# A change to a kernel

A Trainium2 kernel in raw Bass. Each change is traced through the code before it is run; then its result is given, and at the end why.

## The inputs

From the reference program:

~~~python
D_MODEL = 1024
BATCH = 1
SEQ = 512
DEPTH = 1
CHUNK = 64
MIX_WIDTH = D_MODEL
POOL_WIDTH = MIX_WIDTH // 2
POOL_WINDOWS = (2, 4, 8, 16)
POOL_GROUPS = len(POOL_WINDOWS)
POOL_GROUP_DIM = POOL_WIDTH // POOL_GROUPS
ATTN_WIDTH = MIX_WIDTH - POOL_WIDTH
HEAD_DIM = 64
N_Q_HEADS = ATTN_WIDTH // HEAD_DIM
N_KV_HEADS = 2
GQA_GROUP = N_Q_HEADS // N_KV_HEADS
KV_WIDTH = N_KV_HEADS * HEAD_DIM
WINDOW = 128
WINDOW_CHUNKS = max(1, int(round(WINDOW / CHUNK)))
IN_WIDTH = POOL_WIDTH + ATTN_WIDTH + 2 * KV_WIDTH
PEER_HEADS = 8
PEER_NKEYS = 128
PEER_EXPERTS = PEER_NKEYS * PEER_NKEYS
PEER_TOPK = 16
PEER_QDIM = 256
PEER_HALF = PEER_QDIM // 2
PEER_TOKEN_BLOCK = 128
PLE_DIM = 256
LN_EPS = 1e-5
DEEPNORM_ALPHA = (2.0 * DEPTH) ** 0.25
DEEPNORM_BETA = (8.0 * DEPTH) ** -0.25
kernel_name = "hybrid_pool_swa_peer_deepnorm"
_drawn_inputs = setup_inputs
def setup_inputs(seed: int = 0) -> dict:
    key = jax.random.key(seed)
    ks = jax.random.split(key, 24)
    f32 = jnp.float32
    D = D_MODEL
    nrm = lambda k, shape, sc: jax.random.normal(k, shape, f32) * sc
    return {
        "x": nrm(ks[0], (BATCH, SEQ, D), 1.0),
        "p": nrm(ks[1], (DEPTH, BATCH, SEQ, PLE_DIM), 1.0),
        "ln_in_g": 1.0 + nrm(ks[2], (D,), 0.02),
        "ln_in_b": nrm(ks[3], (D,), 0.02),
        "w_in": nrm(ks[4], (DEPTH, D, IN_WIDTH), D ** -0.5),
        "pool_w": nrm(ks[5], (DEPTH, POOL_GROUPS, POOL_GROUP_DIM, POOL_GROUP_DIM), POOL_GROUP_DIM ** -0.5),
        "pool_scale": 1.0 + nrm(ks[6], (DEPTH, POOL_WIDTH), 0.02),
        "attn_sinks": nrm(ks[7], (DEPTH, N_Q_HEADS), 0.5),
        "w_o": nrm(ks[8], (DEPTH, MIX_WIDTH, D), MIX_WIDTH ** -0.5 * DEEPNORM_BETA),
        "ln1_g": 1.0 + nrm(ks[9], (DEPTH, D), 0.02),
        "ln1_b": nrm(ks[10], (DEPTH, D), 0.02),
        "peer_wq": nrm(ks[11], (DEPTH, D, PEER_HEADS * PEER_QDIM), D ** -0.5),
        "peer_subkeys": nrm(ks[12], (DEPTH, PEER_HEADS, 2, PEER_NKEYS, PEER_HALF), PEER_HALF ** -0.5),
        "peer_u": nrm(ks[13], (DEPTH, PEER_EXPERTS, D), D ** -0.5),
        "peer_v": nrm(ks[14], (DEPTH, PEER_EXPERTS, D), DEEPNORM_BETA),
        "ple_w": nrm(ks[15], (DEPTH, PLE_DIM, D), PLE_DIM ** -0.5 * DEEPNORM_BETA),
        "ple_gate_w": nrm(ks[16], (DEPTH, D, D), D ** -0.5),
        "ple_gate_b": nrm(ks[17], (DEPTH, D), 0.01),
        "ln2_g": 1.0 + nrm(ks[18], (DEPTH, D), 0.02),
        "ln2_b": nrm(ks[19], (DEPTH, D), 0.02),
    }
def setup_inputs(seed=0):
    import zlib
    import numpy as np
    out = dict(_drawn_inputs(seed))
    spreads = {}
    factors = {'pool_scale': 2.742,
     'attn_sinks': 18.644,
     'ple_gate_b': 57.938,
     'ln2_g': 8.472,
     'ln2_b': 8.285}
    for name, (base, spread) in spreads.items():
        noise = np.random.default_rng([zlib.crc32(name.encode()), seed]).standard_normal(out[name].shape)
        drawn = base * np.exp(spread * noise) if base else spread * noise
        out[name] = __import__('jax').numpy.asarray(drawn.astype(out[name].dtype))
    for name, factor in factors.items():
        out[name] = (out[name] * factor).astype(out[name].dtype)
    return out
~~~

## The kernel

This version passes the check below. Parts that the changes do not touch are left out, as marked.

~~~python
from contextlib import ExitStack
import numpy as np
import concourse.bass as bass
from concourse import mybir
F32 = mybir.dt.float32
F16 = mybir.dt.float16
U32 = mybir.dt.uint32
ALU = mybir.AluOpType
ACT = mybir.ActivationFunctionType
AX = mybir.AxisListType
P = 128
D = 1024
T = 512
TT = T // P
ND = TT - 1
TD = ND * P
KD = D // P
HALF = 512
CHUNK = 64
HD = 64
NCH = T // CHUNK
PAIRS = 4
GROUPS = 4
WINDOWS = (2, 4, 8, 16)
PAD = 16
HEADS = 8
K = 16
NKEY = 128
N_IN, N_O, N_Q, N_G, N_U = 10, 8, 16, 8, 128
COLUMNS = ("k", "v", "q0", "q1", "u0", "q2", "u1", "q3", "u2", "u3")
IN_SBUF = {name: i + 1 for i, name in enumerate(COLUMNS)}
T_IN = 0
T_O = T_IN + N_IN
T_Q = T_O + N_O
T_G = T_Q + N_Q
T_U = T_G + N_G
AREA = 21500
RING = 4
SPLIT_AHEAD = 2
LOAD_AHEAD = 6
S_ACT = 16.0
S_W = 256.0
S_V = 16.0
S_G = 64.0
ALPHA = 2.0 ** 0.25
EPS = 1e-5
NEG = -1e30
LOWEST = -3.0e38
U_TOPK = 24
U_SOFTMAX = 8
U_GATES = TD // 8
POOL_FIRST, POOL_TILES = T_Q + SPLIT_AHEAD, N_Q + N_G + U_TOPK + U_SOFTMAX
U_EARLY = U_TOPK + U_SOFTMAX + U_GATES
N_BOTH = N_U - U_EARLY
T_BOTH = T_U + U_EARLY
T_LATE = T_BOTH + 2 * N_BOTH
N_LATE = U_EARLY
T_ALL = T_LATE + N_LATE
KEPT = 8
STORED = (N_LATE - KEPT) // 4
EIGHTS = N_BOTH // 8
TOK = 32
GCH = TD // TOK
HK = HEADS * K
ROW_RING = 4
EIGHT_DOTS = (20, 20, 20, 20)
EIGHT_SUMS = (24, 24)
assert U_GATES + sum(EIGHT_DOTS) == HK and sum(EIGHT_SUMS) + N_LATE == HK
assert len(EIGHT_DOTS) + len(EIGHT_SUMS) == EIGHTS and N_LATE % 8 == 0
BATCH = 16
VG = 4
FINAL_ORDER = (ND, *range(ND))
POOL_ADDS = ((0, 2), (0, 1, 2), (0, 1, 2))
def norm_order(stage):
    return FINAL_ORDER if stage == 2 else range(TT)
def turn_bank(stage, i):
    return i % 4 if stage else i
def norm_batch(stage, i):
    return 0 if stage == 0 else 1 + TT * (stage - 1) + i
class Tile:
    def __init__(self, c, k=0, it=0):
        self.c, self.k, self.it = c, k, it
        self.n = c + k * it if k else c
        self.slot = c % RING
        self.round = c // RING + (k // RING) * it if k else c // RING
    def plus(self, d):
        return Tile(self.c + d, self.k, self.it)
    @property
    def scale(self):
        is_v = self.c >= T_LATE - 2 or T_BOTH + 3 <= self.c and (self.c - T_BOTH) % 2 == 1
        return S_V if is_v else S_W
class Tally:
    def __init__(self, eng, sem):
        self.eng, self.sem, self.count, self.turns = eng, sem, 0, 0
    def mark(self, instruction):
        instruction.then_inc(self.sem, 1)
        self.count += 1
    def settle(self):
        self.eng.wait_ge(self.sem, self.turns + self.count)
    def link(self, instruction):
        self.mark(instruction)
        self.settle()
def at_least(eng, sem, value):
    if isinstance(value, int) and value <= 0:
        return
    eng.wait_ge(sem, value)
def layer(nc, tiles, u_rows, v_rows, x, ple_in, ple_w, norms, gate_b, small, pool_w, subkeys, alibi, ident, iota_oh, iota_k,
          out):
    gelu_dram = nc.dram_tensor("gelu_scratch", [STORED, P, VG, TD], F32, kind="Internal").ap()
    gates_dram = nc.dram_tensor("gates_scratch", [GCH, P, P, TOK], F32, kind="Internal").ap()
    with ExitStack() as ctx:
        def sb(name, shape, dt=F32):
            return ctx.enter_context(nc.sbuf_tensor(name, shape, dt))
        def sem(name):
            return ctx.enter_context(nc.semaphore(name))
        bank = ctx.enter_context(nc.psum_tensor("bank", [P, 8, HALF], F32))
        raw = sb("raw", [P, RING, D])
        cut = sb("cut", [P, RING, 2, D], F16)
        hn = sb("hn", [P, TT, D])
        hT = sb("hT", [P, 2, KD, T], F16)
        norm_rows = sb("norm_rows", [P, 2, D])
# ... lines 122 to 125 left out
        variance = sb("variance", [P, TT])
        std = sb("std", [P, TT])
        rstd = sb("rstd", [P, TT])
        newton = sb("newton", [P, TT])
        shift = sb("shift", [P, TT])
        pool_scale_s = sb("pool_scale_s", [P, GROUPS])
        small_sb = sb("small_sb", [P, 8 + GROUPS + GROUPS * PAD])
        sink = small_sb[:, 0:8]
        pool_scale = small_sb[:, 8:8 + GROUPS]
        inv_count = small_sb[:, 8 + GROUPS:].rearrange("p (g t) -> p g t", g=GROUPS)
        ident_sb = sb("ident_sb", [P, P])
        iota_oh_sb = sb("iota_oh_sb", [P, NKEY], F16)
        iota_k_sb = sb("iota_k_sb", [P, K * K], F16)
        area = sb("area", [P, AREA])
        taken = [0]
        def part(shape, dt=F32):
            size = int(np.prod(shape)) * (2 if dt == F16 else 4) // 4
            a = area[:, taken[0]:taken[0] + size]
            taken[0] += size
            assert taken[0] <= AREA, taken
            if dt != F32:
                a = a.bitcast(dt)
            names = "abcd"[:len(shape)]
            if len(shape) > 1:
                a = a.rearrange(f"p ({' '.join(names)}) -> p {' '.join(names)}",
                                **{c: s for c, s in zip(names, shape)})
            return a
# ... lines 153 to 191 left out
        staged = part([2, 4, BATCH, 2], F16)
        gelu_out = sb("gelu_out", [P, VG, TD])
        ple_gate = sb("ple_gate", [P, 8, HALF])
        ple_in_sb = gelu_out[:, :, :].rearrange("p s t -> p (s t)")[:, 0:2 * T].rearrange("p (k t) -> p k t", k=2)
        ple_w_sb = ple_gate[:, 0:4, :].rearrange("p (k a) n -> p k (a n)", k=2)
        ple_sb = sb("ple_sb", [P, 8, HALF])
        onehot = ple_gate[:, :, :].rearrange("p a b -> p (a b)").bitcast(F16).rearrange(
            "p (s t n) -> p s t n", s=4, t=BATCH)
        sparse_sum = ple_gate[:, 2 * ND:, :].rearrange("p a n -> p (a n)")
        expert_rows = ple_sb[:, :, :].rearrange("p (s a) n -> p s (a n)", s=ROW_RING)
        expert_f = sb("expert_f", [P, HK])
        expert_id = sb("expert_id", [P, HK], U32)
        dots_now = sb("dots_now", [P, 24])
# ... lines 205 to 212 left out
        assert taken[0] <= picks_at
        taken[0] = 0
        gelu_in = part([2, VG, TD])
        gates_in = part([2, GCH, VG, TOK])
        weight = part([RING, TD])
        weight_cut = part([RING, 2, TD], F16)
        ident_in, consts_in, tables_in, ple_loaded, subkeys_in, norms_in = (sem(n) for n in (
            "ident_in", "consts_in", "tables_in", "ple_loaded", "subkeys_in", "norms_in"))
        x_in = [sem(f"x_in{t}") for t in range(TT)]
        tile_in = [sem(f"tile_in{s}") for s in range(RING)]
        hi_cut, lo_cut, tile_used = sem("hi_cut"), sem("lo_cut"), sem("tile_used")
        raw_scaled = sem("raw_scaled")
        columns_out = sem("columns_out")
        stats_done, rstd_done, norm_done = sem("stats_done"), sem("rstd_done"), sem("norm_done")
        shift_done, centred, rows_scaled = sem("shift_done"), sem("centred"), sem("rows_scaled")
        turned, turned_hi, turned_lo = sem("turned"), sem("turned_hi"), sem("turned_lo")
        pads_zero, v_turned, v_band_done = sem("pads_zero"), sem("v_turned"), sem("v_band_done")
        s_done, s_out, max_done, exp_done, probs_done = (sem(n) for n in (
            "s_done", "s_out", "max_done", "exp_done", "probs_done"))
        probs_turned, probs_T_done, pv_done, o_hi, o_lo = (sem(n) for n in (
            "probs_turned", "probs_T_done", "pv_done", "o_hi", "o_lo"))
        pool_d_done, pool_prod, pool_own, scale_done, y_hi, y_lo = (sem(n) for n in (
            "pool_d_done", "pool_prod", "pool_own", "scale_done", "y_hi", "y_lo"))
# ... lines 236 to 257 left out
        def _(sp):
            def load(t):
                at_least(sp, lo_cut, t.plus(1 - RING).n)
                src = tiles[t.n] if isinstance(t.n, int) else tiles[bass.ds(t.n, 1)].rearrange("a p n -> (a p) n")
                sp.dma_start(raw[:, t.slot, :], src).then_inc(tile_in[t.slot], 16)
            def store_gelu(group, slot, expert):
                sp.wait_ge(columns_out, N_IN + N_Q + 1 + expert)
                dst = gelu_dram[group, :, slot, :] if isinstance(group, int) else \
                    gelu_dram[bass.ds(group, 1), :, slot, :].rearrange("a p t -> (a p) t")
                sp.dma_start(dst, gelu_out[:, slot, :]).then_inc(gelu_stored[slot], 16)
            def load_gates(group, first, parity):
                at_least(sp, weight_done, VG * (group - 1))
                sp.dma_start(gates_in[:, parity],
                             gates_dram[:, :, bass.ds(first, VG), :].rearrange("c p e t -> p c e t")
                             ).then_inc(gates_loaded[parity], 16)
            def load_gelu(group, parity):
                src = gelu_dram[group] if isinstance(group, int) else \
                    gelu_dram[bass.ds(group, 1)].rearrange("a p e t -> (a p) e t")
                sp.dma_start(gelu_in[:, parity], src).then_inc(gelu_loaded[parity], 16)
            def load_norms(stage):
                at_least(sp, norm_done, TT * stage)
                sp.dma_start(norm_rows[:], norms[stage].partition_broadcast(P)).then_inc(norms_in, 16)
            for t in range(TT):
                sp.dma_start(hn[:, t, :], x[t * P:(t + 1) * P, :]).then_inc(x_in[t], 16)
            load_norms(0)
            sp.dma_start(ident_sb[:], ident).then_inc(ident_in, 16)
            load(Tile(0))
            load(Tile(1))
            load(Tile(2))
            sp.dma_start(alibi_sb, alibi).then_inc(consts_in, 16)
            sp.dma_start(small_sb[:], small).then_inc(consts_in, 16)
            sp.dma_start(pool_w_sb, pool_w).then_inc(consts_in, 16)
            load(Tile(3))
            sp.dma_start(ple_in_sb, ple_in).then_inc(ple_loaded, 16)
            sp.dma_start(ple_w_sb, ple_w).then_inc(ple_loaded, 16)
            sp.dma_start(iota_oh_sb[:], iota_oh).then_inc(tables_in, 16)
            sp.dma_start(iota_k_sb[:], iota_k).then_inc(tables_in, 16)
            sp.dma_start(gate_b_row[:], gate_b.partition_broadcast(P)).then_inc(tables_in, 16)
            load_norms(1)
            for n in range(4, T_Q + RING):
                load(Tile(n))
            sp.wait_ge(resid_done, 8)
            sp.dma_start(subkeys_sb, subkeys).then_inc(subkeys_in, 16)
            for n in range(T_Q + RING, T_Q + LOAD_AHEAD):
                load(Tile(n))
            load_norms(2)
            for n in range(T_Q, T_U):
# ... lines 305 to 371 left out
            for i, t in enumerate(FINAL_ORDER):
                sp.wait_ge(final_done, i + 1)
                sp.dma_start(out[t * P:(t + 1) * P, :], hn[:, t, :]).then_inc(stored, 16)
            sp.wait_ge(stored, 16 * TT)
        @block.gpsimd
        def _(pool):
            own = Tally(pool, pool_own)
            def add_b(stage):
                for i in POOL_ADDS[stage]:
                    pool.wait_ge(rows_scaled, TT * stage + i + 1)
                    done, before = (final_done, 0) if stage == 2 else (norm_done, TT * stage)
                    at_least(pool, done, before + i)
                    rows_t = hn[:, norm_order(stage)[i], :]
                    nc.gpsimd.tensor_tensor(rows_t, rows_t, norm_rows[:, 1, :], ALU.add).then_inc(done, 1)
            add_b(0)
            pool.wait_ge(pads_zero, 3)
            pool.wait_ge(consts_in, 16 * 3)
            for g in range(GROUPS):
                pool.wait_ge(columns_out, IN_SBUF[f"u{g}"])
                u = pool_u[:, g, :]
                cur, start, step, bufs = u, 0, 1, [pool_a, pool_b]
                while step < WINDOWS[g]:
                    start += step
# ... lines 395 to 404 left out
                nc.gpsimd.tensor_tensor(pool_d[:, g, :], pool_d[:, g, :], u[:, PAD:],
                                        ALU.subtract).then_inc(pool_d_done, 1)
            add_b(1)
            pool.wait_ge(lo_cut, POOL_FIRST)
            with pool.Fori(0, POOL_TILES // 4) as it:
                for j in range(4):
                    t = Tile(POOL_FIRST + j, 4, it)
                    pool.wait_ge(hi_cut, t.n + 1)
                    pool.wait_ge(tile_used, t.n - RING + 1)
                    nc.gpsimd.tensor_tensor(cut[:, t.slot, 1, :], raw[:, t.slot, :], cut[:, t.slot, 0, :],
                                            ALU.subtract).then_inc(lo_cut, 1)
            pool.wait_ge(ids_done, 1)
            pool.wait_ge(ple_added, ND)
            pool.wait_ge(gated, TT)
            for kind, table in ((0, u_rows), (1, v_rows)):
# ... lines 420 to 427 left out
        def _(pe):
            def ple_products(first):
                for b in (first, first + 1):
                    at_least(pe, ple_out, b - 1)
                    for k in range(2):
                        mm = nc.tensor.matmul(bank[:, 4 + b % 2, :], ple_in_sb[:, k, (b // 2) * P:(b // 2 + 1) * P],
                                              ple_w_sb[:, k, (b % 2) * HALF:(b % 2 + 1) * HALF],
                                              start=(k == 0), stop=(k == 1))
                    mm.then_inc(ple_prod, 1)
            def turn(stage, mine=range(2 * TT)):
                for i in mine:
                    t, kh = i // 2, i % 2
                    pe.wait_ge(norm_done, TT * stage + t + 1)
                    if stage:
                        pe.wait_ge(turned_hi, KD * stage + i - 3)
                        pe.wait_ge(turned_lo, KD * stage + i - 3)
                    for k in range(4):
                        last = nc.tensor.transpose(bank[:, turn_bank(stage, i), k * P:(k + 1) * P],
                                                   hn[:, t, (4 * kh + k) * P:(4 * kh + k + 1) * P], ident_sb[:])
                    last.then_inc(turned, 1)
            def columns(t, index, parity, width=T, first_bank=4):
                pe.wait_ge(lo_cut, t.n + 1)
                at_least(pe, columns_out, index - 1)
                for k in range(KD):
                    w = [cut[:, t.slot, part_, k * P:(k + 1) * P] for part_ in range(2)]
                    dst = bank[:, first_bank + parity, 0:width]
                    nc.tensor.matmul(dst, w[0], hT[:, 0, k, 0:width], start=(k == 0), stop=False)
                    nc.tensor.matmul(dst, w[0], hT[:, 1, k, 0:width], start=False, stop=False)
                    last = nc.tensor.matmul(dst, w[1], hT[:, 0, k, 0:width], start=False, stop=(k == KD - 1))
                last.then_inc(tile_used, 1)
            def tokens(t, lhs, first, last_tile, count=None, token_tiles=TT):
                pe.wait_ge(lo_cut, t.n + 1)
# ... lines 460 to 484 left out
            def values():
                pe.wait_ge(columns_out, 2)
                for c in range(NCH):
                    last = nc.tensor.transpose(bank[:, 6 + c // 4, (c % 4) * P:(c % 4 + 1) * P],
                                               vT[:, c * CHUNK:c * CHUNK + P], ident_sb[:])
                last.then_inc(v_turned, 1)
            def attn_scores(m):
                j, kv = m // 2, m % 2
                pe.wait_ge(columns_out, IN_SBUF[f"q{j}"])
                at_least(pe, s_out, m - 1)
                r = slice(kv * HD, (kv + 1) * HD)
                for c in range(NCH):
                    last = nc.tensor.matmul(
                        bank[(c % 2) * CHUNK:(c % 2 + 1) * CHUNK, m % 2, (c // 2) * P:(c // 2 + 1) * P],
                        qT[r, j, c * CHUNK:(c + 1) * CHUNK], kT[r, c * CHUNK:c * CHUNK + P],
                        start=True, stop=True, skip_group_check=True)
                last.then_inc(s_done, 1)
            def turn_probs(m, pooled=0):
                pe.wait_ge(probs_done, m + 1)
                at_least(pe, probs_T_done, m - 1)
                at_least(pe, y_lo, pooled)
                for t in range(TT):
                    last = nc.tensor.transpose(bank[:, 2 + m % 2, t * P:(t + 1) * P], probs[:, m % 2, t, :],
                                               ident_sb[:])
                last.then_inc(probs_turned, 1)
            def attend(m):
                j, kv = m // 2, m % 2
# ... lines 512 to 515 left out
                for c in range(NCH):
                    last = nc.tensor.matmul(bank[r, 6 + j % 2, c * CHUNK:(c + 1) * CHUNK], v_band[:, c, r],
                                            probs_T[:, m % 2, c * CHUNK:(c + 1) * CHUNK],
                                            start=True, stop=True, skip_group_check=True)
                last.then_inc(pv_done, 1)
            def pool_product(g, turned_m):
                pe.wait_ge(pool_d_done, g + 1)
                pe.wait_ge(probs_T_done, turned_m)
                at_least(pe, y_lo, g - 1)
                nc.tensor.matmul(bank[:, 2 + g % 2, :], pool_w_sb[:, g, :], pool_d[:, g, :],
                                 start=True, stop=True).then_inc(pool_prod, 1)
            pe.wait_ge(ident_in, 16)
            turn(0)
            pe.wait_ge(turned_lo, KD)
            pe.wait_ge(pads_zero, 3)
            pe.wait_ge(consts_in, 16 * 3)
            for n in range(3):
                columns(Tile(n), n, n % 2)
            values()
            attn_scores(0)
            columns(Tile(3), 3, 1)
            attn_scores(1)
            columns(Tile(4), 4, 0)
# ... lines 539 to 599 left out
            def retrieve(it):
                for j in range(4):
                    columns(Tile(T_Q + j, 4, it), N_IN + 4 * it + j, j % 2)
                    if j:
                        key_scores(4 * it + j - 1, j - 1, N_IN + 4 * it + j - 1)
                key_scores(4 * it + 3, 3, N_IN + 4 * it + 3)
# ... lines 606 to 639 left out
            def build_gates(it):
                for s in range(2):
                    for j in range(4):
                        c = U_TOPK + U_SOFTMAX + 4 * s + j
                        columns(Tile(T_U + c, 8, it), u_index + c + 8 * it, j % 2, TD, 6)
                        if j % 2:
                            gate_products(4 * it + 2 * s + j // 2, j // 2)
# ... lines 647 to 669 left out
            def late(e):
                fixed = isinstance(e, int)
                for v in range(8 - RING if fixed else 8):
                    t = Tile(T_LATE + 8 * e + v) if fixed else Tile(T_LATE + v, 8, e)
                    pe.wait_ge(weight_lo, N_BOTH + 8 * e + v + 1)
                    tokens(t, lambda a, v=v: weight_cut[:, v % RING, a, :], False, False, None, ND)
# ... lines 676 to 681 left out
        def _(act):
            def split_hi(t):
                act.wait_ge(tile_in[t.slot], 16 * (t.round + 1))
                at_least(act, tile_used, t.n - RING + 1)
                nc.scalar.activation(cut[:, t.slot, 0, :], raw[:, t.slot, :], ACT.Copy,
                                     scale=t.scale).then_inc(hi_cut, 1)
            def scale_and_split_hi(t):
                act.wait_ge(tile_in[t.slot], 16 * (t.round + 1))
                nc.scalar.activation(raw[:, t.slot, :], raw[:, t.slot, :], ACT.Copy,
                                     scale=S_W).then_inc(raw_scaled, 1)
                act.wait_ge(raw_scaled, t.n - POOL_FIRST + 1)
                act.wait_ge(tile_used, t.n - RING + 1)
                nc.scalar.activation(cut[:, t.slot, 0, :], raw[:, t.slot, :], ACT.Copy).then_inc(hi_cut, 1)
            def take_ple(first):
                for b in (first, first + 1):
                    act.wait_ge(ple_prod, b + 1)
                    nc.scalar.activation(ple_sb[:, b, :], bank[:, 4 + b % 2, :], ACT.Copy).then_inc(ple_out, 1)
            def turn_hi(stage, mine=range(2 * TT)):
                for i in mine:
                    t, kh = i // 2, i % 2
                    act.wait_ge(turned, KD * stage + i + 1)
                    nc.scalar.activation(hT[:, 0, 4 * kh:4 * kh + 4, t * P:(t + 1) * P],
                                         bank[:, turn_bank(stage, i), :].rearrange("p (k t) -> p k t", k=4), ACT.Copy,
                                         scale=S_ACT).then_inc(turned_hi, 1)
            def take(n, dst):
                act.wait_ge(tile_used, n + 1)
                nc.scalar.activation(dst, bank[:, 4 + n % 2, :], ACT.Copy,
                                     scale=1 / (S_W * S_ACT)).then_inc(columns_out, 1)
            def exponentials(m):
                act.wait_ge(max_done, m + 1)
                for t in range(TT):
                    nc.scalar.activation(probs[:, m % 2, t, :], probs[:, m % 2, t, :], ACT.Exp,
                                         bias=neg_max[:, m % 2, t:t + 1],
                                         accum_out=row_sum[:, m % 2, t:t + 1])
                nc.scalar.activation(sink_exp[:, m % 2, :], neg_max[:, m % 2, :], ACT.Exp,
                                     bias=sink[:, m:m + 1]).then_inc(exp_done, 1)
            def take_probs_T(m):
                act.wait_ge(probs_turned, m + 1)
                at_least(act, pv_done, m - 1)
                nc.scalar.activation(probs_T[:, m % 2, :], bank[:, 2 + m % 2, :], ACT.Copy).then_inc(probs_T_done, 1)
            def take_o(j):
                act.wait_ge(pv_done, 2 * j + 2)
                nc.scalar.activation(mixT[:, 0, j, :], bank[:, 6 + j % 2, :], ACT.Copy,
                                     scale=S_ACT).then_inc(o_hi, 1)
            def roots(stage, i=None):
                order = norm_order(stage)
                mine = range(TT) if i is None else (i,)
                cols = slice(0, TT) if i is None else slice(order[i], order[i] + 1)
                n = norm_batch(stage, i)
                act.wait_ge(stats_done, n + 1)
                nc.scalar.activation(std[:, cols], variance[:, cols], ACT.Sqrt).then_inc(rstd_done, 1)
                act.wait_ge(shift_done, n + 1)
                for m in mine:
                    t = order[m]
                    nc.scalar.activation(hn[:, t, :], hn[:, t, :], ACT.Identity, bias=shift[:, t:t + 1],
                                         scale=rstd[:, t:t + 1]).then_inc(centred, 1)
            def take_y(g):
                act.wait_ge(pool_prod, g + 1)
                act.wait_ge(scale_done, 1)
                nc.scalar.activation(mixT[:, 0, PAIRS + g, :], bank[:, 2 + g % 2, :], ACT.Copy,
                                     scale=pool_scale_s[:, g:g + 1]).then_inc(y_hi, 1)
            roots(0)
            split_hi(Tile(0))
            split_hi(Tile(1))
            turn_hi(0)
            act.wait_ge(pads_zero, 3)
            act.wait_ge(consts_in, 16 * 3)
            split_hi(Tile(2))
            take(0, kT[:, CHUNK:])
            split_hi(Tile(3))
            take(1, vT[:, CHUNK:])
            split_hi(Tile(4))
            take(2, qT[:, 0, :])
            act.wait_ge(v_turned, 1)
            for c in range(2):
                nc.scalar.activation(v_band[:, 4 * c:4 * c + 4, :],
                                     bank[:, 6 + c, :].rearrange("p (a b) -> p a b", a=4),
                                     ACT.Copy).then_inc(v_band_done, 1)
            split_hi(Tile(5))
            exponentials(0)
# ... lines 762 to 813 left out
            def take_scores(hp, j):
                act.wait_ge(scores_done, hp + 1)
                dst = scores[:, hp, :] if isinstance(hp, int) else \
                    scores[:, bass.ds(hp, 1), :].rearrange("p a n -> p (a n)")
                nc.scalar.activation(dst, bank[:, 6 + j % 2, :], ACT.Copy).then_inc(scores_out, 1)
# ... lines 819 to 897 left out
            def weight_high(i, slot, last_use):
                act.wait_ge(weight_done, i + 1)
                if last_use is not None:
                    act.wait_ge(tile_used, last_use + 1)
                nc.scalar.activation(weight_cut[:, slot, 0, :], weight[:, slot, :], ACT.Copy).then_inc(weight_hi, 1)
# ... lines 903 to 906 left out
            def v_tile(i):
                if isinstance(i, int) and i >= N_BOTH - 2:
                    return T_LATE + i - N_BOTH
                return T_BOTH + 3 + 2 * i
# ... lines 911 to 934 left out
            def late(e):
                fixed = isinstance(e, int)
                for v in range(8):
                    t = Tile(T_LATE + 8 * e + v) if fixed else Tile(T_LATE + v, 8, e)
                    if not fixed or t.n + SPLIT_AHEAD < T_ALL:
                        split_hi(t.plus(SPLIT_AHEAD))
                        weight_high(N_BOTH + 8 * e + v + 2, (v + 2) % RING, T_LATE + 8 * e + v + 2 - RING)
# ... lines 942 to 947 left out
        def _(dve):
            own = Tally(dve, dve_own)
            def split_lo(t):
                dve.wait_ge(hi_cut, t.n + 1)
                at_least(dve, tile_used, t.n - RING + 1)
                nc.vector.scalar_tensor_tensor(out=cut[:, t.slot, 1, :], in0=raw[:, t.slot, :], scalar=t.scale,
                                               in1=cut[:, t.slot, 0, :], op0=ALU.mult,
                                               op1=ALU.subtract).then_inc(lo_cut, 1)
            def turn_lo(stage):
                for i in range(2 * TT):
                    t, kh = i // 2, i % 2
                    dve.wait_ge(turned_hi, KD * stage + i + 1)
                    nc.vector.scalar_tensor_tensor(
                        out=hT[:, 1, 4 * kh:4 * kh + 4, t * P:(t + 1) * P],
                        in0=bank[:, turn_bank(stage, i), :].rearrange("p (k t) -> p k t", k=4), scalar=S_ACT,
                        in1=hT[:, 0, 4 * kh:4 * kh + 4, t * P:(t + 1) * P], op0=ALU.mult,
                        op1=ALU.subtract).then_inc(turned_lo, 1)
            def layer_norm(stage, i):
                t = norm_order(stage)[i]
                dve.wait_ge(centred, TT * stage + i + 1)
                dve.wait_ge(norms_in, 16 * (stage + 1))
                nc.vector.tensor_tensor(hn[:, t, :], hn[:, t, :], norm_rows[:, 0, :],
                                        ALU.mult).then_inc(rows_scaled, 1)
            def add_b(stage, i):
                t = norm_order(stage)[i]
                dve.wait_ge(rows_scaled, TT * stage + i + 1)
                done, before = (final_done, 0) if stage == 2 else (norm_done, TT * stage)
                at_least(dve, done, before + i)
                nc.vector.tensor_tensor(hn[:, t, :], hn[:, t, :], norm_rows[:, 1, :], ALU.add).then_inc(done, 1)
            def row_stats(t):
                for h in range(2):
                    own.mark(nc.vector.bn_stats(stats[:, t, 6 * h:6 * h + 6], hn[:, t, h * HALF:(h + 1) * HALF]))
            def row_moments(stage, eps, i=None):
                mine = range(TT) if i is None else (norm_order(stage)[i],)
                cols = slice(mine[0], mine[-1] + 1)
                own.settle()
                for t in mine:
                    own.mark(nc.vector.bn_aggr(moments[:, t, :], stats[:, t, :]))
                own.settle()
                nc.vector.tensor_scalar(variance[:, cols], moments[:, cols, 1], eps, None,
                                        ALU.add).then_inc(stats_done, 1)
                dve.wait_ge(rstd_done, norm_batch(stage, i) + 1)
                r, n = rstd[:, cols], newton[:, cols]
                own.link(nc.vector.reciprocal(r, std[:, cols]))
                own.link(nc.vector.tensor_tensor(n, r, r, ALU.mult))
                own.link(nc.vector.tensor_tensor(n, n, variance[:, cols], ALU.mult))
                own.link(nc.vector.tensor_scalar(n, n, -0.5, 1.5, ALU.mult, ALU.add))
                own.link(nc.vector.tensor_tensor(r, r, n, ALU.mult))
                nc.vector.scalar_tensor_tensor(out=shift[:, cols], in0=moments[:, cols, 0], scalar=-1.0, in1=r,
                                               op0=ALU.mult, op1=ALU.mult).then_inc(shift_done, 1)
# ... lines 998 to 1010 left out
            def normalise(m):
                dve.wait_ge(exp_done, m + 1)
                own.link(nc.vector.tensor_tensor(denom[:, m % 2, :], row_sum[:, m % 2, :], sink_exp[:, m % 2, :],
                                                 ALU.add))
                own.link(nc.vector.reciprocal(inv_den[:, m % 2, :], denom[:, m % 2, :]))
                nc.vector.tensor_tensor(probs[:, m % 2], probs[:, m % 2],
                                        inv_den[:, m % 2, :].unsqueeze(2).to_broadcast([P, TT, P]),
                                        ALU.mult).then_inc(probs_done, 1)
            def take_o(j):
                dve.wait_ge(o_hi, j + 1)
                nc.vector.scalar_tensor_tensor(out=mixT[:, 1, j, :], in0=bank[:, 6 + j % 2, :], scalar=S_ACT,
                                               in1=mixT[:, 0, j, :], op0=ALU.mult,
                                               op1=ALU.subtract).then_inc(o_lo, 1)
            def take_y(g):
                dve.wait_ge(y_hi, g + 1)
                nc.vector.scalar_tensor_tensor(out=mixT[:, 1, PAIRS + g, :], in0=bank[:, 2 + g % 2, :],
                                               scalar=pool_scale_s[:, g:g + 1], in1=mixT[:, 0, PAIRS + g, :],
                                               op0=ALU.mult, op1=ALU.subtract).then_inc(y_lo, 1)
            nc.vector.memset(kT[:, 0:CHUNK], 0.0).then_inc(pads_zero, 1)
            nc.vector.memset(vT[:, 0:CHUNK], 0.0).then_inc(pads_zero, 1)
            nc.vector.memset(pool_u[:, :, 0:PAD], 0.0).then_inc(pads_zero, 1)
            dve.wait_ge(pads_zero, 3)
            for t in range(TT):
                dve.wait_ge(x_in[t], 16)
                row_stats(t)
            row_moments(0, EPS)
            for i in range(TT):
                layer_norm(0, i)
            for i in (1, 3):
                add_b(0, i)
            split_lo(Tile(0))
            split_lo(Tile(1))
            turn_lo(0)
            split_lo(Tile(2))
            dve.wait_ge(consts_in, 16 * 3)
            nc.vector.tensor_scalar(pool_scale_s[:], pool_scale, S_ACT, None, ALU.mult).then_inc(scale_done, 1)
            dve.wait_ge(scale_done, 1)
            split_lo(Tile(3))
            split_lo(Tile(4))
            mask_and_max(0)
            split_lo(Tile(5))
# ... lines 1052 to 1083 left out
                split_lo(Tile(n))
            for t in range(TT):
                if t < TT - 1:
                    dve.wait_ge(mix_done, t + 1)
                else:
                    dve.wait_ge(tile_used, T_Q)
                for h in range(2):
                    rows_b = hn[:, t, h * HALF:(h + 1) * HALF]
                    nc.vector.scalar_tensor_tensor(out=rows_b, in0=bank[:, 2 * t + h, :],
                                                   scalar=1 / (S_W * S_ACT * ALPHA), in1=rows_b, op0=ALU.mult,
                                                   op1=ALU.add).then_inc(resid_done, 1)
                dve.wait_ge(resid_done, 2 * t + 2)
                row_stats(t)
# ... lines 1097 to 1102 left out
            for n in range(T_Q, T_Q + SPLIT_AHEAD):
                split_lo(Tile(n))
            def top16(values, index, source, spare):
                rows_n = source.shape[1]
                def settle():
                    own.settle()
                    own.mark(nc.vector.memset(word[:], 0.0))
# ... lines 1110 to 1156 left out
            def top_k(head):
                dve.wait_ge(scores_out, 2 * head + 2)
                top16(top_v.rearrange("p s t k -> p (s t) k"), top_i.rearrange("p s t k -> p (s t) k"),
                      scores[:, 2 * head:2 * head + 2, :].rearrange("p s (t n) -> p (s t) n", t=TT), replaced)
                add_sides()
                top16(sum_v, sum_i, sums, sums_rep)
                pick(head)
            GATES_OWN = 25
# ... lines 1165 to 1174 left out
            def add_gate_b(tt):
                dve.wait_ge(gate_lin, 2 * tt + 2)
                gate_t = ple_gate[:, 2 * tt:2 * tt + 2, :].rearrange("p a n -> p (a n)")
                nc.vector.tensor_tensor(gate_t, gate_t, gate_b_row[:], ALU.add).then_inc(gate_biased, 1)
# ... lines 1179 to 1206 left out
            def dot(j, g_round):
                dve.wait_ge(rows_in[j % ROW_RING], 16 * (g_round + 1))
                own.settle()
                own.mark(nc.vector.memset(word[:], 0.0))
                slot = expert_rows[:, j % ROW_RING, :]
                nc.vector.tensor_tensor_reduce(slot, slot, hn[:, ND, :], 1.0, 0.0, ALU.mult, ALU.add,
                                               dots_now[:, j:j + 1]).then_inc(rows_used, 1)
            def keep_dots(first, count):
                dve.wait_ge(rows_used, first + count)
                own.link(nc.vector.tensor_copy(dots[:, bass.ds(first, count)], dots_now[:, 0:count]))
# ... lines 1217 to 1246 left out
            def build_gates_loop(it):
                own.turns, own.count = GATES_OWN * (it - 1), before
                build_gates(it, False)
                keep_dots(8 * it, 8)
                assert own.count - before == GATES_OWN, own.count - before
# ... lines 1252 to 1254 left out
            def make_weight(i, slot, parity, rounds, values, ready, target):
                dve.wait_ge(gates_loaded[parity], 16 * (rounds + 1))
                dve.wait_ge(ready, target)
                at_least(dve, weight_lo, i - RING + 1)
                nc.vector.tensor_tensor(
                    weight[:, slot, :].rearrange("p (c t) -> p c t", t=TOK),
                    values.rearrange("p (c t) -> p c t", t=TOK),
                    gates_in[:, parity, :, slot, :], ALU.mult).then_inc(weight_done, 1)
            def make_both(e, q):
                i = 8 * e + q
                make_weight(i, q % RING, (q // 4) % 2, e + q // 8, gelu_out[:, q % VG, :], columns_out,
                            N_IN + N_Q + U_EARLY + i + 1)
# ... lines 1267 to 1274 left out
            def weight_low(i, slot):
                dve.wait_ge(weight_hi, i + 1)
                nc.vector.tensor_tensor(weight_cut[:, slot, 1, :], weight[:, slot, :], weight_cut[:, slot, 0, :],
                                        ALU.subtract).then_inc(weight_lo, 1)
            def weights_now(first, count):
                dve.wait_ge(rows_used, HK + first)
                own.link(nc.vector.tensor_copy(sparse_w_now[:, 0:count], sparse_w[:, bass.ds(first, count)]))
            def add_row(j, a, a_round):
                dve.wait_ge(rows_in[j % ROW_RING], 16 * (HK // ROW_RING + a_round + 1))
                dve.wait_ge(rows_used, HK + a)
                nc.vector.scalar_tensor_tensor(out=sparse_sum, in0=expert_rows[:, j % ROW_RING, :],
                                               scalar=sparse_w_now[:, j:j + 1], in1=sparse_sum,
                                               op0=ALU.mult, op1=ALU.add).then_inc(rows_used, 1)
# ... lines 1288 to 1321 left out
            def both_dots(e, first, count):
                both(e, lambda j: dot(j, first // ROW_RING + j // ROW_RING), count)
                keep_dots(first, count)
            def both_sums(e, first, count):
                weights_now(first, count)
                both(e, lambda j: add_row(j, first + j, first // ROW_RING + j // ROW_RING), count)
# ... lines 1328 to 1387 left out
def _tables():
# ... lines 1389 to 1392 left out
    alibi = np.tile(-slopes[None, :, None] * dist[:, None, :], (2, 1, 1)).astype(np.float32)
    counts = np.stack([1.0 / np.minimum(np.arange(1, PAD + 1), w) for w in WINDOWS]).astype(np.float32)
    counts = np.broadcast_to(counts.reshape(1, -1), (P, GROUPS * PAD))
    onehot = np.broadcast_to(np.arange(NKEY, dtype=np.float16)[None, :], (P, NKEY))
    keys = np.broadcast_to(np.repeat(np.arange(K, dtype=np.float16), K)[None, :], (P, K * K))
    return alibi, counts, np.eye(P, dtype=np.float32), onehot, keys
def kernel(x, p, ln_in_g, ln_in_b, w_in, pool_w, pool_scale, attn_sinks, w_o, ln1_g, ln1_b, peer_wq,
# ... lines 1400 to 1402 left out
    alibi, counts, ident, onehot, keys = _tables()
# ... lines 1404 to 1419 left out
    turns = np.stack([u[U_EARLY + 2:], v[U_EARLY:-2]], axis=1).reshape(-1, P, D)
    tiles = np.concatenate([by_columns(w_in, N_IN), by_rows(w_o), by_columns(a(peer_wq)[0], N_Q),
                            by_rows(a(ple_gate_w)[0]), u[:U_EARLY + 2], turns, v[-2:], v[:U_EARLY]])
    order = [m // 2 + 4 * (m % 2) for m in range(8)]
    small = np.concatenate([
        np.broadcast_to(a(attn_sinks)[0][order][None, :], (P, 8)),
        a(pool_scale)[0].reshape(GROUPS, P).T, counts], axis=1)
    arrays = {
        "tiles": c(tiles),
        "u_rows": c(a(peer_u)[0]),
        "v_rows": c(a(peer_v)[0]),
        "x": c(a(x).reshape(T, D)),
        "ple_in": c(a(p).reshape(T, 2, P).transpose(2, 1, 0)),
# ... lines 1433 to 1445 left out
    args = [nc.dram_tensor(f"{n}_dram", v_.shape, mybir.dt.from_np(v_.dtype), kind="ExternalInput").ap()
            for n, v_ in arrays.items()]
    out = nc.dram_tensor("out_dram", [T, D], F32, kind="ExternalOutput").ap()
# ... lines 1449 to 1452 left out
~~~

## The check

Each version is built for the chip and then run in the instruction-level simulator with its race detector on. The run must end, and the outputs must be finite and agree with the reference within bounds. A version can fail by a data race, a semaphore race, a deadlock, NaN or inf, wrong values, a read of memory that it has not written, or a refusal by the build. The simulator fills memory that was never written with NaN and refuses most reads of bytes that still belong to an earlier tile. The race detector takes semaphore waits and drains, with what follows from them, as order. Queue order serves between TensorE's matmuls and transposes, except in the row-tile case below; on another engine it does not order a compute instruction's write after an earlier compute instruction's read, whatever the distance. It also counts as data races, when nothing orders them, two engines on one PSUM bank and 32-partition quadrant, reads included; two matmuls from different row tiles of one tiling mode into one bank and quadrant; and two Pool instructions in which different Q7 cores both read or both write the same 16 partitions, the cores being counted from each operand's start partition. A wait on an engine's compute instruction covers its earlier compute instructions. Most reads of SBUF or PSUM bytes last written under another tensor's name are refused, padding included.

## Change 1, to the kernel above

~~~diff
--- before.py
+++ after.py
@@ -70,11 +70,11 @@
 BATCH = 16
 VG = 4
 FINAL_ORDER = (ND, *range(ND))
-POOL_ADDS = ((0, 2), (0, 1, 2), (0, 1, 2))
+POOL_ADDS = ((), (0, 1, 2), (0, 1, 2))
 def norm_order(stage):
     return FINAL_ORDER if stage == 2 else range(TT)
 def turn_bank(stage, i):
-    return i % 4 if stage else i
+    return i % 4 if stage else (0, 1, 2, 3, 5, 6, 7, 0)[i]
 def norm_batch(stage, i):
     return 0 if stage == 0 else 1 + TT * (stage - 1) + i
 class Tile:
@@ -129,10 +129,11 @@
         newton = sb("newton", [P, TT])
         shift = sb("shift", [P, TT])
         pool_scale_s = sb("pool_scale_s", [P, GROUPS])
-        small_sb = sb("small_sb", [P, 8 + GROUPS + GROUPS * PAD])
+        small_sb = sb("small_sb", [P, 8 + GROUPS + GROUPS * PAD + 2 * KD])
         sink = small_sb[:, 0:8]
         pool_scale = small_sb[:, 8:8 + GROUPS]
-        inv_count = small_sb[:, 8 + GROUPS:].rearrange("p (g t) -> p g t", g=GROUPS)
+        inv_count = small_sb[:, 8 + GROUPS:8 + GROUPS + GROUPS * PAD].rearrange("p (g t) -> p g t", g=GROUPS)
+        gain_cols = small_sb[:, 8 + GROUPS + GROUPS * PAD:].rearrange("p (w k) -> p w k", w=2)
         ident_sb = sb("ident_sb", [P, P])
         iota_oh_sb = sb("iota_oh_sb", [P, NKEY], F16)
         iota_k_sb = sb("iota_k_sb", [P, K * K], F16)
@@ -195,6 +196,7 @@
         ple_in_sb = gelu_out[:, :, :].rearrange("p s t -> p (s t)")[:, 0:2 * T].rearrange("p (k t) -> p k t", k=2)
         ple_w_sb = ple_gate[:, 0:4, :].rearrange("p (k a) n -> p k (a n)", k=2)
         ple_sb = sb("ple_sb", [P, 8, HALF])
+        x_turned = ple_sb
         onehot = ple_gate[:, :, :].rearrange("p a b -> p (a b)").bitcast(F16).rearrange(
             "p (s t n) -> p s t n", s=4, t=BATCH)
         sparse_sum = ple_gate[:, 2 * ND:, :].rearrange("p a n -> p (a n)")
@@ -216,8 +218,8 @@
         gates_in = part([2, GCH, VG, TOK])
         weight = part([RING, TD])
         weight_cut = part([RING, 2, TD], F16)
-        ident_in, consts_in, tables_in, ple_loaded, subkeys_in, norms_in = (sem(n) for n in (
-            "ident_in", "consts_in", "tables_in", "ple_loaded", "subkeys_in", "norms_in"))
+        ident_in, small_in, consts_in, tables_in, ple_loaded, subkeys_in, norms_in = (sem(n) for n in (
+            "ident_in", "small_in", "consts_in", "tables_in", "ple_loaded", "subkeys_in", "norms_in"))
         x_in = [sem(f"x_in{t}") for t in range(TT)]
         tile_in = [sem(f"tile_in{s}") for s in range(RING)]
         hi_cut, lo_cut, tile_used = sem("hi_cut"), sem("lo_cut"), sem("tile_used")
@@ -226,6 +228,8 @@
         stats_done, rstd_done, norm_done = sem("stats_done"), sem("rstd_done"), sem("norm_done")
         shift_done, centred, rows_scaled = sem("shift_done"), sem("centred"), sem("rows_scaled")
         turned, turned_hi, turned_lo = sem("turned"), sem("turned_hi"), sem("turned_lo")
+        gained_by_dve, gained_by_act = sem("gained_by_dve"), sem("gained_by_act")
+        centred_by_dve = sem("centred_by_dve")
         pads_zero, v_turned, v_band_done = sem("pads_zero"), sem("v_turned"), sem("v_band_done")
         s_done, s_out, max_done, exp_done, probs_done = (sem(n) for n in (
             "s_done", "s_out", "max_done", "exp_done", "probs_done"))
@@ -279,22 +283,23 @@
                 sp.dma_start(norm_rows[:], norms[stage].partition_broadcast(P)).then_inc(norms_in, 16)
             for t in range(TT):
                 sp.dma_start(hn[:, t, :], x[t * P:(t + 1) * P, :]).then_inc(x_in[t], 16)
-            load_norms(0)
             sp.dma_start(ident_sb[:], ident).then_inc(ident_in, 16)
+            sp.dma_start(small_sb[:], small).then_inc(small_in, 16)
             load(Tile(0))
             load(Tile(1))
             load(Tile(2))
             sp.dma_start(alibi_sb, alibi).then_inc(consts_in, 16)
-            sp.dma_start(small_sb[:], small).then_inc(consts_in, 16)
             sp.dma_start(pool_w_sb, pool_w).then_inc(consts_in, 16)
             load(Tile(3))
+            load_norms(0)
             sp.dma_start(ple_in_sb, ple_in).then_inc(ple_loaded, 16)
             sp.dma_start(ple_w_sb, ple_w).then_inc(ple_loaded, 16)
             sp.dma_start(iota_oh_sb[:], iota_oh).then_inc(tables_in, 16)
             sp.dma_start(iota_k_sb[:], iota_k).then_inc(tables_in, 16)
             sp.dma_start(gate_b_row[:], gate_b.partition_broadcast(P)).then_inc(tables_in, 16)
-            load_norms(1)
             for n in range(4, T_Q + RING):
+                if n == T_O + 4:
+                    load_norms(1)
                 load(Tile(n))
             sp.wait_ge(resid_done, 8)
             sp.dma_start(subkeys_sb, subkeys).then_inc(subkeys_in, 16)
@@ -383,9 +388,14 @@
                     at_least(pool, done, before + i)
                     rows_t = hn[:, norm_order(stage)[i], :]
                     nc.gpsimd.tensor_tensor(rows_t, rows_t, norm_rows[:, 1, :], ALU.add).then_inc(done, 1)
-            add_b(0)
+            pool.wait_ge(norms_in, 16)
+            pool.wait_ge(turned_lo, KD)
+            for t in range(TT):
+                nc.gpsimd.tensor_tensor(hn[:, t, :], hn[:, t, :], norm_rows[:, 0, :], ALU.mult).then_inc(rows_scaled, 1)
+                pool.wait_ge(rows_scaled, t + 1)
+                nc.gpsimd.tensor_tensor(hn[:, t, :], hn[:, t, :], norm_rows[:, 1, :], ALU.add).then_inc(norm_done, 1)
             pool.wait_ge(pads_zero, 3)
-            pool.wait_ge(consts_in, 16 * 3)
+            pool.wait_ge(consts_in, 16 * 2)
             for g in range(GROUPS):
                 pool.wait_ge(columns_out, IN_SBUF[f"u{g}"])
                 u = pool_u[:, g, :]
@@ -445,10 +455,22 @@
                         last = nc.tensor.transpose(bank[:, turn_bank(stage, i), k * P:(k + 1) * P],
                                                    hn[:, t, (4 * kh + k) * P:(4 * kh + k + 1) * P], ident_sb[:])
                     last.then_inc(turned, 1)
-            def columns(t, index, parity, width=T, first_bank=4):
+            def turn_columns():
+                pe.wait_ge(centred, 2)
+                pe.wait_ge(centred_by_dve, 2)
+                for k in range(KD):
+                    if k == KD - 1:
+                        pe.wait_ge(gained_by_dve, 1)
+                    for t in range(TT):
+                        last = nc.tensor.transpose(bank[:, turn_bank(0, k), t * P:(t + 1) * P],
+                                                   hn[:, t, k * P:(k + 1) * P], ident_sb[:])
+                    last.then_inc(turned, 1)
+            def columns(t, index, parity, width=T, first_bank=4, as_turned=False):
                 pe.wait_ge(lo_cut, t.n + 1)
                 at_least(pe, columns_out, index - 1)
                 for k in range(KD):
+                    if as_turned:
+                        pe.wait_ge(turned_lo, k + 1)
                     w = [cut[:, t.slot, part_, k * P:(k + 1) * P] for part_ in range(2)]
                     dst = bank[:, first_bank + parity, 0:width]
                     nc.tensor.matmul(dst, w[0], hT[:, 0, k, 0:width], start=(k == 0), stop=False)
@@ -525,11 +547,12 @@
                 nc.tensor.matmul(bank[:, 2 + g % 2, :], pool_w_sb[:, g, :], pool_d[:, g, :],
                                  start=True, stop=True).then_inc(pool_prod, 1)
             pe.wait_ge(ident_in, 16)
-            turn(0)
-            pe.wait_ge(turned_lo, KD)
+            turn_columns()
+            columns(Tile(0), 0, 0, as_turned=True)
             pe.wait_ge(pads_zero, 3)
-            pe.wait_ge(consts_in, 16 * 3)
-            for n in range(3):
+            pe.wait_ge(consts_in, 16 * 2)
+            pe.wait_ge(small_in, 16)
+            for n in range(1, 3):
                 columns(Tile(n), n, n % 2)
             values()
             attn_scores(0)
@@ -731,7 +754,7 @@
                 act.wait_ge(stats_done, n + 1)
                 nc.scalar.activation(std[:, cols], variance[:, cols], ACT.Sqrt).then_inc(rstd_done, 1)
                 act.wait_ge(shift_done, n + 1)
-                for m in mine:
+                for m in mine if stage else range(2):
                     t = order[m]
                     nc.scalar.activation(hn[:, t, :], hn[:, t, :], ACT.Identity, bias=shift[:, t:t + 1],
                                          scale=rstd[:, t:t + 1]).then_inc(centred, 1)
@@ -740,12 +763,32 @@
                 act.wait_ge(scale_done, 1)
                 nc.scalar.activation(mixT[:, 0, PAIRS + g, :], bank[:, 2 + g % 2, :], ACT.Copy,
                                      scale=pool_scale_s[:, g:g + 1]).then_inc(y_hi, 1)
+            def gain(k):
+                act.wait_ge(turned, k + 1)
+                nc.scalar.activation(x_turned[:, k, :], bank[:, turn_bank(0, k), :], ACT.Identity,
+                                     bias=gain_cols[:, 1, k:k + 1],
+                                     scale=gain_cols[:, 0, k:k + 1]).then_inc(gained_by_act, 1)
+            def gained_hi(k):
+                act.wait_ge(gained_by_act if k % 2 else gained_by_dve, k // 2 + 1)
+                nc.scalar.activation(hT[:, 0, k, :], x_turned[:, k, :], ACT.Copy, scale=S_ACT).then_inc(turned_hi, 1)
             roots(0)
             split_hi(Tile(0))
+            act.wait_ge(small_in, 16)
+            gain(1)
+            gained_hi(0)
+            gain(3)
+            gained_hi(1)
+            gained_hi(2)
+            gain(5)
+            gained_hi(3)
+            gained_hi(4)
+            gain(7)
+            gained_hi(5)
+            gained_hi(6)
+            gained_hi(7)
             split_hi(Tile(1))
-            turn_hi(0)
             act.wait_ge(pads_zero, 3)
-            act.wait_ge(consts_in, 16 * 3)
+            act.wait_ge(consts_in, 16 * 2)
             split_hi(Tile(2))
             take(0, kT[:, CHUNK:])
             split_hi(Tile(3))
@@ -1034,15 +1077,35 @@
                 dve.wait_ge(x_in[t], 16)
                 row_stats(t)
             row_moments(0, EPS)
-            for i in range(TT):
-                layer_norm(0, i)
-            for i in (1, 3):
-                add_b(0, i)
+            dve.wait_ge(shift_done, 1)
+            for t in range(2, TT):
+                nc.vector.tensor_scalar(hn[:, t, :], hn[:, t, :], rstd[:, t:t + 1], shift[:, t:t + 1], ALU.mult,
+                                        ALU.add).then_inc(centred_by_dve, 1)
             split_lo(Tile(0))
+            def gain(k):
+                dve.wait_ge(turned, k + 1)
+                nc.vector.tensor_scalar(x_turned[:, k, :], bank[:, turn_bank(0, k), :], gain_cols[:, 0, k:k + 1],
+                                        gain_cols[:, 1, k:k + 1], ALU.mult, ALU.add).then_inc(gained_by_dve, 1)
+            def gained_lo(k):
+                dve.wait_ge(turned_hi, k + 1)
+                nc.vector.scalar_tensor_tensor(out=hT[:, 1, k, :], in0=x_turned[:, k, :], scalar=S_ACT,
+                                               in1=hT[:, 0, k, :], op0=ALU.mult, op1=ALU.subtract).then_inc(turned_lo, 1)
+            dve.wait_ge(small_in, 16)
+            gain(0)
+            gain(2)
+            gained_lo(0)
+            gained_lo(1)
+            gain(4)
+            gained_lo(2)
+            gained_lo(3)
+            gain(6)
+            gained_lo(4)
+            gained_lo(5)
+            gained_lo(6)
+            gained_lo(7)
             split_lo(Tile(1))
-            turn_lo(0)
             split_lo(Tile(2))
-            dve.wait_ge(consts_in, 16 * 3)
+            dve.wait_ge(consts_in, 16 * 2)
             nc.vector.tensor_scalar(pool_scale_s[:], pool_scale, S_ACT, None, ALU.mult).then_inc(scale_done, 1)
             dve.wait_ge(scale_done, 1)
             split_lo(Tile(3))
@@ -1087,6 +1150,7 @@
                     dve.wait_ge(mix_done, t + 1)
                 else:
                     dve.wait_ge(tile_used, T_Q)
+                dve.wait_ge(norm_done, t + 1)
                 for h in range(2):
                     rows_b = hn[:, t, h * HALF:(h + 1) * HALF]
                     nc.vector.scalar_tensor_tensor(out=rows_b, in0=bank[:, 2 * t + h, :],
@@ -1423,7 +1487,7 @@
     order = [m // 2 + 4 * (m % 2) for m in range(8)]
     small = np.concatenate([
         np.broadcast_to(a(attn_sinks)[0][order][None, :], (P, 8)),
-        a(pool_scale)[0].reshape(GROUPS, P).T, counts], axis=1)
+        a(pool_scale)[0].reshape(GROUPS, P).T, counts, a(ln_in_g).reshape(KD, P).T, a(ln_in_b).reshape(KD, P).T], axis=1)
     arrays = {
         "tiles": c(tiles),
         "u_rows": c(a(peer_u)[0]),
~~~

### Trace

1. The hunks, in order.
- `POOL_ADDS[0]` becomes empty; `turn_bank(0, i)` becomes banks 0,1,2,3,5,6,7,0.
- `small_sb` gains `2 * KD` = 16 columns per partition, with the view `gain_cols`; `inv_count` gets an end.
- `x_turned` is another Python name for `ple_sb`.
- New semaphores are `small_in`, `gained_by_dve`, `gained_by_act` and `centred_by_dve`.
- SP: `small` loads under `small_in`, `load_norms(0)` moves later, `load_norms(1)` moves to before Tile 14.
- Pool: stage-0 multiply and add of all four `hn` rows, touching `rows_scaled` and `norm_done`.
- PE: `turn_columns`, and `columns(..., as_turned=True)` for Tile 0 in bank 4.
- ACT: stage-0 `roots` centres only `range(2)`; `gain` and `gained_hi` replace `turn_hi(0)`.
- DVE: centres rows 2 and 3 itself; `gain` and `gained_lo` replace `layer_norm(0, i)`, `add_b(0, i)` and `turn_lo(0)`; a `norm_done` wait precedes each residual.
- Host: `small` gets g and b, 8 columns each.

2. Widths of `small`. The tile has 8 + 4 + 64 + 16 = 92 columns; the host supplies 8 + 4 + 64 + 8 + 8 = 92. `reshape(KD, P).T` gives column k, partition p as feature kP + p, which matches partition p of transposed block k. The operands of `gain` are `[P, 1]` fp32 scalars, legal on both engines, with one PSUM tensor input.

3. Stage-0 centring. Can DVE overwrite `hn[:, 2, :]` while its own `bn_stats` is reading? `dve.wait_ge(shift_done, 1)` waits on a later DVE instruction, which covers the statistics reads and the writes of `rstd` and `shift`. ACT waits on the same count. PE waits for `centred` 2 and `centred_by_dve` 2, so all four rows are finished before a transpose.

4. Bank reuse. k = 0 to 6 use banks 0,1,2,3,5,6,7; k = 7 returns to bank 0 after `gained_by_dve` 1, and `gain(0)` is the only reader of the first contents. ACT's `gain(7)` waits for `turned` 8. Tile 0 accumulates in bank 4, which no transpose touches. Bank 5 for Tile 1 is guarded by `lo_cut` 2, incremented on DVE after all its gains. Banks 6 and 7 in `values()` come after PE has waited for `turned_lo` 8, behind both gains. No conflict appears.

5. Could the interleaved queues of ACT and DVE wait in a circle? ACT runs gain1, hi0, gain3, hi1, hi2, gain5, hi3, hi4, gain7, hi5, hi6, hi7. DVE runs gain0, gain2, lo0, lo1, gain4, lo2, lo3, gain6, lo4 to lo7.
- hi0 needs `gained_by_dve` 1 and hi2 needs 2; both gains precede lo0.
- hi4 needs 3, which is gain4 after lo1, and lo1 needs only `turned_hi` 2.
- hi6 needs 4, which is gain6 after lo3, and lo3 needs only `turned_hi` 4.
- hi1, hi3, hi5 and hi7 need `gained_by_act` 1,2,3,4, all issued before them.
The first phase therefore advances to `turned_lo` 8. Each `gained_lo(k)` read of `x_turned` is ordered through `turned_hi` k + 1.

6. Pool now rewrites `hn`. Can it collide with a transpose? `pool.wait_ge(turned_lo, KD)` follows every transpose through the gains, so it cannot. The multiply-to-add dependence has `pool.wait_ge(rows_scaled, t + 1)`. `inv_count` has no `small_in` wait on Pool, but DVE waited for it before its gains and Pool waited for `turned_lo`: ordered transitively.

7. Norm rows. `load_norms(0)` has no wait at stage 0. `load_norms(1)` waits for `norm_done` 4, which Pool reaches from `norms_in` 16 and `turned_lo` 8; neither needs Tile 14. The reload of `norm_rows` is thus after Pool's last stage-0 read, and the later `norms_in` increments cannot satisfy Pool's first wait.

8. Counts shared with later stages. `turned`, `turned_hi` and `turned_lo` end stage 0 at 8 = `KD`, as `turn(1)` expects. `rows_scaled` and `norm_done` end at 4 = `TT`. Does `centred` also end at 4? The incrementing line is in `roots`: `for m in mine if stage else range(2):` with `.then_inc(centred, 1)`. Stage 0 gives two trips. DVE's two centrings increment `centred_by_dve`, a different semaphore. So stage 0 ends with `centred` = 2, where the earlier kernel ended with 4.

9. Who waits on it afterwards? `layer_norm` is outside every hunk and still has `dve.wait_ge(centred, TT * stage + i + 1)`. The hunk offsets confirm this: 43 lines are added by the end of the ACT hunk, and the DVE hunk at 1034 maps to 1077, so nothing changed between. For stage 1 the targets are 5, 6, 7, 8. `roots` at stage 1 supplies one increment per row, four in all, and lifts 2 to 3, 4, 5, 6. The targets 7 and 8 for i = 2 and i = 3 are out of reach within stage 1.

10. Could a stage-2 increment fill the gap? Stage-2 `roots` waits for `stats_done` at `norm_batch(2, i) + 1` = 6 or more. Those increments come from DVE's `row_moments(2, ...)`, behind the stage-1 layer norm in DVE's in-order queue. DVE sits at `centred` 7 at the latest. If the calls interleave row by row it stops earlier, at target 5 with `centred` 3 or so. The calls in DVE lines 1097 to 1102 and in ACT's omitted lines are left out, so the exact row is unknown.

11. Is stage-1 `layer_norm` really needed? Pool's `add_b(1)` waits for `rows_scaled` 5, 6, 7. Pool gives four at stage 0, and the only other printed incrementer is `layer_norm`, whose stage-0 calls this diff removes. `turn(1)` then waits for `norm_done` 5 to 8. With DVE held, Pool, PE and ACT all stop behind it.

12. Remaining places. The `x_turned` bytes are reused by `take_ple` only after ACT has seen `tile_used` 1, behind `columns(Tile(0))` and hence `turned_lo` 8. The new residual wait `norm_done` t + 1 is met by Pool and orders its add before DVE's read. No earlier race shows in the printed lines.

13. Weighing: stage 0 is soundly ordered, while the unshifted `centred` target leaves the stage-1 normalisation two counts short on every schedule. The forecast is a hang with DVE in `layer_norm(1, ...)`, before any output is stored.

Verdict before the run: it deadlocks (chance of passing: 3 in 100).

### Result

The version deadlocked.

~~~text
DeadlockException: Deadlock detected!
simulate(): machine quiescent with 23 timeline(s) still parked — deadlock:
  Core 0: ACT waits for DVE, DVE waits for ACT.
  The program has branches, so an instruction said to be still to come may never run.
  Core 0: ACT is stuck at I-6248 (Activation, kernel.py:755): stats_done (Sem120) is 3 and must be >= 4. DVE I-7965 (TensorScalarPtr, kernel.py:1030) would add 1, but comes 8 instructions after I-7953, where DVE is stuck; 5 more instructions would add to it.
  Core 0: DVE is stuck at I-7953 (EventSemaphore, just before kernel.py:1012): centred (Sem124) is 4 and must be >= 5. ACT I-6250 (Activation, kernel.py:759) would add 1, but comes 1 instruction after I-6248, where ACT is stuck; 5 more instructions would add to it.
  Core 0: PE is stuck at I-2754 (Matmult, kernel.py:443): resid_done (Sem152) is 4 and must be >= 6. DVE I-7957 
~~~

## Trying a fix

Steps 8 and 9 found it: DVE's `centred` 4 against 5 is `layer_norm(1, 0)` after ACT centred rows 0 and 1; ACT's `stats_done` 3 against 4 is `roots(1, 2)`. The target must drop by two, keeping DVE's centring on `centred_by_dve`; no other printed wait slips.

~~~diff
--- before.py
+++ after.py
@@ -1008,5 +1008,5 @@
             def layer_norm(stage, i):
                 t = norm_order(stage)[i]
-                dve.wait_ge(centred, TT * stage + i + 1)
+                dve.wait_ge(centred, TT * stage + i - 1)
                 dve.wait_ge(norms_in, 16 * (stage + 1))
                 nc.vector.tensor_tensor(hn[:, t, :], hn[:, t, :], norm_rows[:, 0, :],
~~~

The targets become 3 to 6 at stage 1 and 7 to 10 at stage 2, exactly one per ACT row after the two of stage 0, so each still covers its own row. `layer_norm` no longer runs at stage 0. Its `rows_scaled` increments stay behind Pool's stage-0 waits through `norms_in` 32, which follows `norm_done` 4. A race or a stale count in left-out lines, hidden by the deadlock, is the remaining risk; a pass is likely. Chance of passing: 88 in 100.

The patched version passed the check.

The pass, in the simulator and not on a chip, confirms the shifted target: the hang is gone, and nothing else was exposed. It cures the fault. Stage-1 targets 3 to 6 and stage-2 targets 7 to 10 each count their own row, with no added order and nothing given up. The -1 depends on `range(2)` in `roots`: a different split of the rows changes this offset too, along with DVE's `range(2, TT)` and PE's waits on `centred` and `centred_by_dve`.

## Why change 1 failed

The deciding rule, from the code, is that, for each wait to count its own row, the base of a running target must equal the increments made in all earlier stages: with a larger base the wait can be for increments that never come, and with a smaller one it can pass early. Before the change ACT centred all four rows in stage 0, so `TT * stage` was that sum. PE's wait on `resid_done` is a consequence.

A chip would be expected to hang too (not run). The Trainium skill's page Debugging Trainium Hangs names unsatisfiable semaphore waits as a cause of hangs.

The trace in hindsight. The forecast of a hang was right. Step 8 decided it, and step 9 drew the missing counts. Step 10 has one false figure: "at target 5 with `centred` 3 or so"; the count there is 2 + 2 = 4. That step had marked the call order as left out. The message settles the doubt: DVE stops at target 5, after the statistics of stage-1 rows 0 and 1, and not at 7. Step 12 placed `take_ple` without its printed call sites. The trace named no second fault, and the pass of the patched version showed none.

To carry over. When some increments of a cumulative semaphore are dropped or move to another one, recompute the old semaphore's total at the end of that stage and compare it with every later target, including waits outside the diff.
